# A change to a kernel

A Trainium2 kernel in raw Bass. Each change is traced through the code before it is run; then its result is given, and at the end why.

## The inputs

From the reference program:

~~~python
D_MODEL = 2048
BATCH = 1
SEQ = 256
DEPTH = 1
DEC_BATCH = 8
DEC_SEQ = 1
PAST_LEN = 2048
PAGE_SIZE = 128
EPS = 1e-6
MIX_WIDTH = D_MODEL
GLA_WIDTH = MIX_WIDTH // 2
GDN_WIDTH = MIX_WIDTH - GLA_WIDTH
GLA_HEADS = 4
GLA_DV = GLA_WIDTH // GLA_HEADS
GLA_DK = GLA_DV // 2
GLA_KW = GLA_HEADS * GLA_DK
GLA_GATE_RANK = 16
GLA_GATE_TEMP = 16.0
GDN_HEADS = 8
GDN_DV = GDN_WIDTH // GDN_HEADS
GDN_DK = GDN_DV
GDN_KW = GDN_HEADS * GDN_DK
GDN_VW = GDN_HEADS * GDN_DV
GDN_CONV_DIM = 2 * GDN_KW + GDN_VW
CONV_W = 4
CHUNK = 64
N_MEM = 256
XA_HEADS = 4
XA_HD = D_MODEL // XA_HEADS
D_FF = ((8 * D_MODEL + 767) // 768) * 256
IN_SIZES = (GLA_KW, GLA_KW, GLA_WIDTH, GLA_WIDTH, GLA_GATE_RANK, GDN_CONV_DIM, GDN_VW, GDN_HEADS, GDN_HEADS)
IN_COLS = sum(IN_SIZES)
kernel_name = "hybrid_gla_gdn_memory_decoder"
~~~

The reference program's inputs, by name, type and shape:

~~~text
x_prompt: float32 [1, 256, 2048]
x_sample: float32 [8, 1, 2048]
mem_prompt: float32 [1, 256, 2048]
cache_mem_k: float32 [1, 8, 256, 4, 512]
cache_mem_v: float32 [1, 8, 256, 4, 512]
state_gla: float32 [1, 8, 4, 128, 256]
state_gdn: float32 [1, 8, 8, 128, 128]
state_conv: float32 [1, 8, 3, 3072]
g_mix: float32 [1, 2048]
w_in: float32 [1, 2048, 7200]
gla_w_gate2: float32 [1, 16, 512]
gla_b_gate: float32 [1, 512]
gla_g_out: float32 [1, 256]
gdn_conv_w: float32 [1, 4, 3072]
gdn_a_log: float32 [1, 8]
gdn_dt_bias: float32 [1, 8]
gdn_g_out: float32 [1, 128]
w_out: float32 [1, 2048, 2048]
g_xattn: float32 [1, 2048]
g_mem: float32 [1, 2048]
xa_w_q: float32 [1, 2048, 2048]
xa_w_k: float32 [1, 2048, 2048]
xa_w_v: float32 [1, 2048, 2048]
xa_w_o: float32 [1, 2048, 2048]
g_ffn: float32 [1, 2048]
ffn_w_gate: float32 [1, 2048, 5632]
ffn_w_up: float32 [1, 2048, 5632]
ffn_w_down: float32 [1, 5632, 2048]
g_final: float32 [2048]
~~~

## The kernel

This version passes the check below. Parts that the changes do not touch are left out, as marked.

~~~python
from contextlib import ExitStack
import concourse.bass as bass
from concourse import mybir
F32 = mybir.dt.float32
R32 = mybir.dt.float32r
U32 = mybir.dt.uint32
ACT = mybir.ActivationFunctionType
ALU = mybir.AluOpType
AX_X = mybir.AxisListType.X
ds = bass.ds
P = 128
D = 2048
KT = D // P
T = 256
NB = 8
TT = T + NB
NC = T // P
EPS = 1e-6
GH, GDK, GDV = 4, 128, 256
HB = 8
RANK = 16
CT = 3 * HB
# ... lines 23 to 40 left out
class Phase:
    def __init__(self, name, slots, k, s0, u0, t0):
        self.name, self.slots, self.k, self.s0, self.u0, self.t0 = name, slots, k, s0, u0, t0
        self.down = k == DK_
        self.loops = slots // 2
# ... lines 46 to 48 left out
def plan():
    runs = [("strip", 1, KT), ("gdn", 12, KT), ("gla", 8, KT), ("r", 4, KT), ("z", 4, KT), ("w_out", 8, KT), ("x_q", 8, KT),
# ... lines 51 to 54 left out
    for name, slots, k in runs:
        out[name] = Phase(name, slots, k, s, u, t)
        s += slots
        u += 1 if name == "strip" else 2 * slots
        t += 1 if name == "strip" else slots if k == DK_ else 2 * slots
    return out
def build(nc, a, o):
    PH = plan()
    LAST = PH["dn1"]
    with ExitStack() as ctx:
# ... lines 65 to 69 left out
        def place(name, shape, dt, at=None):
            n = 4
            for d in shape[1:]:
                n *= d
            if at is None:
                at = Here.at
                Here.at += (n + 31) // 32 * 32
            return nc.alloc_sbuf_tensor_at(name, shape, dt, offset=at)
        cols = place("cols", [P, 87], F32)
        convw = place("convw", [P, CW * CT], F32)
        ident = place("ident", [P, P], F32)
        ones = place("ones", [P, P], F32)
        tri = place("tri", [P, P], F32)
        levels = place("levels", [P, LEVELS, P], F32)
        consts = place("consts", [P, 2], F32)
# ... lines 85 to 87 left out
        sq = place("sq", [P, 2, TT], F32)
# ... lines 89 to 96 left out
        act_hi = place("act_hi", [P, KT, TT], R32)
        act_lo = place("act_lo", [P, KT, TT], R32)
        M0 = Here.at
        cv = place("cv", [P, CT, TT], F32)
        gla = place("gla", [P, 32, TT], F32)
        S0 = Here.at
        strip = place("strip", [P, TT], F32)
        tail = place("tail", [P, 11, CT], F32)
        pre = place("pre", [P, 2, CW - 1 + TT], F32)
        G0 = Here.at
        cst = place("cst", [P, CT, 3 * NB], F32)
        cacc = place("cacc", [P, 2, TT], F32)
        B0 = Here.at
# ... lines 110 to 112 left out
        cwrows = place("cwrows", [CW * CT, P], F32, C0 + 512)
        crows = place("crows", [3 * NB, CT * P], F32, C0 + 1024)
        UNIT = 16 * P * 4
        gE = [place(f"gE{b}", [P, GH, T], F32, C0 + 4096 * b) for b in range(2)]
        gst = place("gst", [P, NB, GH, GDV], F32, C0 + UNIT)
        A1 = C0 + UNIT + 32768
        gq = [place(f"gq{b}", [P, GH, T], F32, A1 + 8192 * b) for b in range(2)]
        gk = [place(f"gk{b}", [P, GH, T], F32, A1 + 8192 * b + 4096) for b in range(2)]
        gb = place("gb", [P, GH, T], F32, A1 + 16384)
        gsc = place("gsc", [P, GH * NC, P], F32, A1 + 20480)
        gkd = place("gkd", [P, GH, T], F32, A1)
        gkdt = place("gkdt", [P, GH * NC, P], F32, A1 + 4096)
        gqd = place("gqd", [P, GH, P], F32, A1 + 8192)
        gs1 = place("gs1", [P, GH, GDV], F32, B0 + 8192)
# ... lines 127 to 133 stand in the diff
        ges = place("ges", [P, GH, NB], F32, G0)
        gqe = place("gqe", [P, GH, NB], F32, G0 + 128)
        gkq = place("gkq", [P, GH, NB], F32, G0 + 256)
        gks = place("gks", [P, GH, NB], F32, G0 + 384)
        gel = place("gel", [P, GH, 1], F32, G0 + 512)
        got = place("got", [P, 8, NB], F32, G0 + 544)
        U = place("U", [P, 16, P], F32, C0)
        Tm = place("Tm", [P, 16, P], F32, C0 + UNIT)
        Y = place("Y", [P, 16, P], F32, C0 + 2 * UNIT)
        Bt = place("Bt", [P, 16, P], F32, C0 + 3 * UNIT)
        Lt = place("Lt", [P, 16, P], F32, C0 + 4 * UNIT)
# ... lines 145 to 151 stand in the diff
        nw = place("nw", [P, HB, P], F32, B0 + 8192)
        bs1 = place("bs1", [P, HB, P], F32, B0 + 12288)
        uu = place("uu", [P, 16, P], F32, S0)
        bsf = place("bsf", [P, HB, P], F32, B0)
        urow = place("urow", [HB * NB, P], F32, B0 + 4096)
        sbc = place("sbc", [P, 2, NB * HB], F32, B0 + 4608)
        sdiag = place("sdiag", [NB, 2, NB, HB], F32, C0 + 8 * UNIT)
        skq = place("skq", [P, NB, HB], F32, C0 + 8 * UNIT + 512)
        su = place("su", [P, NB, HB], F32, B0 + 5888)
        so = place("so", [P, NB, HB], F32, B0 + 6144)
        skq2 = place("skq2", [P, NB, HB], F32, B0 + 6400)
        nsq = gla[:, 8:16, :]
# ... lines 164 to 180 left out
        sc_s = sq[:, 0, 0:2 * NB * XH].rearrange("p (m n) -> p m n", m=2)
        pT_s = sq[:, 0, 2 * NB * XH:4 * NB * XH].rearrange("p (m n) -> p m n", m=2)
        sc_b = sq[:, 0, 4 * NB * XH:4 * NB * XH + 2 * XH].rearrange("p (m h) -> p m h", m=2)
        p_s = sq[0:NB * XH, 1, 0:NM]
        window = sq[:, 0, 5 * NB * XH:7 * NB * XH - 1]
# ... lines 186 to 195 left out
        ps = ctx.enter_context(nc.psum_tensor("ps", [P, 8, 512], F32))
# ... lines 197 to 229 left out
        gla_done = sem("gla_done")
# ... lines 231 to 245 left out
        conv_done = sem("conv_done")
# ... lines 247 to 302 left out
        def products(pe, ph, i, u, hi, lo, k0=0):
            b, n = (ph.u0 + u) % 2, ph.u0 + 4 * i + u
            t = ph.t0 + ph.per * i + (u % 2 if ph.down else u)
            first = not ph.down or u < 2
            last = not ph.down or u >= 2
            if first:
                pe.wait_ge(acc_free, t + (3 if ph.narrow else 1))
            pe.wait_ge(lo_split, n + 1 + LO_CREDIT)
            kk = k0 + (DK_ * (u // 2) if ph.down else 0)
            for k in range(ph.k):
                for m, (w, v) in enumerate(((w_lo, hi), (w_hi, lo), (w_hi, hi))):
                    mm = pe.matmul(ps[:, acc(ph, u), 0:ph.cols], w[b][:, k, :], v[:, kk + k, 0:ph.cols],
                                   start=first and k == 0 and m == 0,
                                   stop=last and k == ph.k - 1 and m == 2)
            mm.then_inc(units_done, 1)
        def acc(ph, u):
            return (ph.t0 + (u % 2 if ph.down else u)) % 4
        def phase_pe(pe, ph, hi, lo):
            with pe.Fori(0, ph.loops) as i:
                for u in range(4):
                    products(pe, ph, i, u, hi, lo)
# ... lines 324 to 335 left out
        N = {}
# ... lines 337 to 346 left out
        def W(eng, name, n):
            eng.wait_ge(N[name], n)
# ... lines 349 to 352 left out
        def dve_take(dve):
            R = rstd[:, :]
            def residual(ph, i, u, base, gain):
                n = i * 2 + (u - 2) if ph.down else i * 4 + u
                tile_wait(dve, ph, i, u)
                dve.tensor_tensor(x[:, ds(n, 1), :], x[:, ds(n, 1), :], out_of(ph, u), ALU.add).then_inc(x_ready, 1)
                dve.wait_ge(x_ready, n + base + KT + 1)
                if gain is not None:
                    g = cols[:, ds(n + gain, 1)]
                    dve.tensor_scalar(act_hi[:, ds(n, 1), :], x[:, ds(n, 1), :], g, None, ALU.mult).then_inc(x_split, 1)
                    dve.wait_ge(x_split, n + base + 1)
                    dve.scalar_tensor_tensor(out=act_lo[:, ds(n, 1), :], in0=x[:, ds(n, 1), :], scalar=g,
                                             in1=act_hi[:, ds(n, 1), :], op0=ALU.mult, op1=ALU.subtract)\
                       .then_inc(acc_free, 1)
            def scaled(dst, r):
                def f(ph, i, u):
                    tile_wait(dve, ph, i, u)
                    dve.tensor_tensor(dst[:, ds(i * 4 + u, 1), 0:ph.cols], out_of(ph, u), r, ALU.mult)\
                       .then_inc(acc_free, 1)
                return f
            def gdn(ph, i, u):
# ... lines 374 to 376 left out
                dve.wait_ge(conv_done, i * 4 + u + 1)
                dve.tensor_tensor(pre[:, b, 3:3 + TT], out_of(ph, u), R, ALU.mult).then_inc(acc_free, 1)
                dve.wait_ge(acc_free, ph.t0 + n + 1 + ACC_CREDIT)
                for j in range(CW):
                    w = convw[:, ds(n + j * CT, 1)]
                    for dst, src in ((cacc[:, b, 0:T], pre[:, b, j:j + T]),
                                     (cacc[:, b, T:TT], cst[:, ds(n, 1), j * NB:(j + 1) * NB] if j < CW - 1
# ... lines 384 to 391 left out
            def gate_up(half):
                def f(ph, i, u):
# ... lines 394 to 405 left out
                    dve.tensor_copy(ff_hi[:, ds(n, 1), :], f_s[:, b, :]).then_inc(gate_in, 1)
                    dve.wait_ge(gate_in, 2 * c + 2)
                    dve.tensor_tensor(ff_lo[:, ds(n, 1), :], f_s[:, b, :], ff_hi[:, ds(n, 1), :], ALU.subtract)\
                       .then_inc(ff_split, 1)
                return f
            def down(last):
                def f(ph, i, u):
# ... lines 413 to 416 left out
                    ins = dve.tensor_tensor(x[:, ds(n, 1), :], x[:, ds(n, 1), :], out_of(ph, u), ALU.add)
# ... lines 418 to 421 left out
        G2 = [a["gla_w_gate2"][0], a["gla_b_gate"][0]]
# ... lines 423 to 427 left out
        def heads_of(bank):
            return ps[:, bank, :].rearrange("p (u t) -> p u t", u=4)
# ... lines 430 to 435 left out
        def _(sp):
# ... lines 437 to 440 left out
                sp.dma_start(grows[r0:r0 + n, :], src.rearrange("(r p) -> r p", p=P)).then_inc(rows_landed, 16)
            sp.dma_start(cwrows[:, :], a["gdn_conv_w"][0].rearrange("j (t p) -> (j t) p", p=P)).then_inc(rows_landed, 16)
            sp.dma_start(crows[:, :], a["state_conv"][0].rearrange("b j c -> (b j) c")).then_inc(crows_landed, 16)
# ... lines 444 to 450 stand in the diff
            def stream(name):
                ph = PH[name]
                with sp.Fori(0, ph.loops) as i:
                    for j in range(2):
# ... lines 455 to 460 stand in the diff
                load(sp, PH["w_out"], 0, j)
            sp.wait_ge(units_done, PH["w_out"].u0 + UNIT_CREDIT)
            sp.dma_start(gst[:, :, :, :], a["state_gla"][0].rearrange("b h k v -> k b h v")).then_inc(N["sstate_landed"], 16)
            W(sp, "tails_copied", 3)
            sp.dma_start(o["conv_p"][0, 0].rearrange("j (t p) -> (j t) p", p=P), tails[0:3 * CT, 0, :]).then_inc(tails_out, 16)
            for b in range(NB):
                sp.dma_start(o["conv_s"][0][b, CW - 2].rearrange("(t p) -> t p", p=P),
                             tails[(b % 4) * CT:(b % 4 + 1) * CT, 1 + b // 4, :]).then_inc(tails_out, 16)
# ... lines 469 to 483 left out
            def rest(name, first):
                ph = PH[name]
                if first:
                    with sp.Fori(1, ph.loops) as i:
# ... lines 488 to 496 left out
            def key_cache(b, h):
                sp.dma_start(kc[h][:, :, :], a["cache_mem_k"][0][ds(b, 1), :, h, :].rearrange("o (m p) d -> p (o m) d", p=P))\
                  .then_inc(kc_landed[h], 16)
            def store_rows(dst, c0, n):
                return sp.dma_start(o[dst][0, 0].rearrange("(c p) h d -> p c (h d)", p=P)[:, :, ds(c0, n)],
                                    vm[:, :, ds(c0, n)])
            for name, b0 in (("mem_k", 0), ("mem_v", NB // 2)):
# ... lines 504 to 517 left out
                with sp.Fori(1, ph.loops) as i:
# ... lines 519 to 551 left out
        def _(pool):
# ... lines 553 to 571 left out
            def squares(k, waits, src, width):
# ... lines 573 to 578 left out
                with pool.Fori(0, KT // 2) as i:
                    for b in range(2):
                        n = i * 2 + b
                        waits(n)
                        pool.tensor_tensor(sq[:, b, 0:width], src[:, ds(n, 1), 0:width], src[:, ds(n, 1), 0:width],
                                           ALU.mult).then_inc(sq_ready, 1)
                        pool.wait_ge(sq_ready, n + base + 1)
                        pool.tensor_tensor(ssq[:, 0:width], ssq[:, 0:width], sq[:, b, 0:width], ALU.add)\
# ... lines 587 to 623 left out
            with pool.Fori(0, KT // 2) as i:
                for b in range(2):
                    n = i * 2 + b
                    W(pool, "m_turned", n + 1)
                    pool.tensor_copy(mt[b], mrows[:, :, ds(i * 2 * P + b * P, P)]).then_inc(mt_ready, 1)
                    pool.wait_ge(m_squared, n + 1 + 2)
                    pool.wait_ge(ssq_ready, n + 2 * KT)
                    pool.tensor_tensor(ssq[:, 0:NM], ssq[:, 0:NM], sq[:, b, 0:NM], ALU.add).then_inc(ssq_ready, 1)
            with pool.Fori(0, KT // 2) as i:
                for b in range(2):
                    pool.wait_ge(acc_free, i * 2 + (PH["mem_k"].t0 + b + 1 + ACC_CREDIT))
                    pool.tensor_copy(kT[:, ds(i * 2 + b, 1), :], vt[b]).then_inc(k_kept, 1)
# ... lines 636 to 640 left out
        def _(pe):
            def turn(dst, src):
                return pe.transpose(dst, src, ident[0:src.shape[0], 0:src.shape[0]])
            def sum_squares(k, width):
                pe.wait_ge(ssq_ready, KT * k)
                pe.matmul(ps[:, 7, 0:width], ones[:, :], ssq[:, 0:width], start=True, stop=True).then_inc(sum_ready, 1)
# ... lines 647 to 649 left out
            turn(ps[:, 4, P:P + CW * CT], cwrows[:, :])
            pe.wait_ge(crows_landed, 16)
            for t in range(CT):
# ... lines 653 to 660 left out
                    turn(ps[:, W4 + k % 4, c * P:(c + 1) * P], xrows[:, c, k * P:(k + 1) * P])
                turn(ps[:, W4 + k % 4, T:TT], xsrow[:, k * P:(k + 1) * P]).then_inc(x_turned, 1)
            pe.wait_ge(x_taken, KT)
# ... lines 664 to 670 stand in the diff
            for c in range(NC):
                turn(ps[:, 0, c * P:(c + 1) * P], strip[:, c * P:(c + 1) * P])
            turn(ps[0:NB, 0, 2 * P:3 * P], strip[:, T:TT])
            pe.wait_ge(conv_done, CT + 2)
            for g, (j0, nj) in enumerate(((0, 3), (3, 4), (7, 4))):
                mm = turn(ps[0:nj * CT, 1, g * P:(g + 1) * P], tail[:, j0:j0 + nj, :].rearrange("p j t -> p (j t)"))
            mm.then_inc(N["turned"], 1)
            pe.wait_ge(scalars_landed, 16 * 3)
            for h in range(GH):
                mm = pe.matmul(ps[:, 4 + h, 0:TT], w2[:, h * P:(h + 1) * P], strip[0:RANK, :], start=True, stop=True)
            mm.then_inc(N["gla_pre"], 1)
            W(pe, "gdn_g", 1)
            for c in range(NC):
                pe.matmul(ps[:, 2, c * HB:(c + 1) * HB], tri[:, :], sm(G_)[:, :, c], start=True, stop=True)
                mm = pe.matmul(ps[:, 2, (2 + c) * HB:(3 + c) * HB], ones[:, :], sm(G_)[:, :, c], start=True, stop=True)
# ... lines 686 to 688 left out
            for n in range(NC * 8):
                c, t = n // 8, n % 8
                mm = turn(unit_ps(4, n), gla[:, 8 + t, c * P:(c + 1) * P])
            mm.then_inc(N["gla_turned"], 1)
            for l in range(LEVELS):
                qs, ks = (gla[:, 0:GH, :], gla[:, GH:2 * GH, :]) if l == 0 else (gq[l % 2], gk[l % 2])
# ... lines 695 to 707 left out
            for t in range(8):
                mm = turn(ps[0:NB, 2 + t // 4, (t % 4) * P:(t % 4 + 1) * P], gla[:, 8 + t, T:TT])
            mm.then_inc(N["gla_turned"], 1)
            W(pe, "gla_tok", 8)
            for h in range(GH):
                pe.matmul(ps[:, h // 2, (h % 2) * GDV:(h % 2 + 1) * GDV], gkdt[:, 2 * h, :],
                          gvt[:, 0, h * GDV:(h + 1) * GDV], start=True, stop=True)
# ... lines 715 to 723 left out
            for h in range(GH):
                mm = pe.matmul(ps[:, h // 2, (h % 2) * GDV:(h % 2 + 1) * GDV], gkdt[:, 2 * h + 1, :],
                               gvt[:, 1, h * GDV:(h + 1) * GDV], start=True, stop=True)
# ... lines 727 to 730 left out
            pe.matmul(ps[:, 4, 0:GH * NB], ones[:, :], gkq[:, :, :].rearrange("p h b -> p (h b)"), start=True, stop=True)
            for b in range(NB):
# ... lines 733 to 739 left out
                bank = (0, 2, 6)[b % 3]
                for m in range(2):
                    mm = pe.matmul(ps[:, bank + m, :], ident[0:NB, b:b + 1].broadcast_to([NB, P]),
# ... lines 743 to 776 stand in the diff
                    tok = slice(c * P, (c + 1) * P)
                    at_n = slice(n * P, (n + 1) * P)
                    pe.matmul(ps[:, b0, at_n], sm(G_)[:, h, c:c + 1].broadcast_to([P, P]), tri[:, :], start=True, stop=True)
                    pe.matmul(ps[:, b0 + 1, at_n], sm(BETA)[:, h, c:c + 1].broadcast_to([P, P]), ident[:, :],
                              start=True, stop=True)
                    pe.matmul(ps[:, b0 + 2, at_n], cv[:, 8 + h, tok], cv[:, 8 + h, tok], start=True, stop=True)
                    mm = pe.matmul(ps[:, b0 + 3, at_n], cv[:, 8 + h, tok], cv[:, h, tok], start=True, stop=True)
# ... lines 784 to 827 left out
            for m in range(2):
                pe.matmul(ps[:, 2, m * 64:(m + 1) * 64], ones[0:NB, :],
                          sdiag[:, m, :, :].rearrange("p b h -> p (b h)"), start=True, stop=True)
            pe.matmul(ps[:, 2, 2 * 64:3 * 64], ones[:, :], skq[:, :, :].rearrange("p b h -> p (b h)"), start=True, stop=True)
            def on_state(b):
                for h in range(HB):
                    n = b * HB + h
                    mm = pe.matmul(ps[:, 3, 2 * n:2 * n + 2], bst[:, b, h, :], cv[:, h:h + 9:8, T + b],
# ... lines 836 to 848 left out
            for g in range(2):
                W(pe, "gdn_e3", g + 1)
                for n in range(4):
                    h = 4 * g + n
                    pe.matmul(unit_ps(4 + g, n), bs1[:, h, :], cv[:, h, P:T], start=True, stop=False)
# ... lines 854 to 866 left out
            for g in range(16):
# ... lines 868 to 874 left out
                if g == 3:
                    W(pe, "norm_sq", 2)
                    for t in range(HB):
                        if t >= 4:
                            W(pe, "norm_rb", GH + 1 + t - 3)
                        pe.matmul(ps[:, (0, 1, 2, 7)[t % 4], 0:TT], ones[:, :], nsq[:, t, :], start=True, stop=True)\
                          .then_inc(N["norm_sum"], 1)
# ... lines 882 to 967 left out
            phase_pe(pe, PH["x_o"], ow_hi, ow_lo)
            sum_squares(4, TT)
            for half in range(2):
                pe.wait_ge(acc_free, PH[f"gu{half}"].t0 + ACC_CREDIT)
                phase_pe(pe, PH[f"gu{half}"], act_hi, act_lo)
                pe.wait_ge(ff_split, HALF_K * (half + 1))
                phase_pe(pe, PH[f"dn{half}"], ff_hi, ff_lo)
# ... lines 975 to 986 left out
        MX, SUM, REC = 0, 1, 2
        SCALE = XD ** -0.5
        @block.scalar
        def _(act):
            def split(ph, i, u):
                split_hi(act, ph, i, u)
            def rms(k, width, n):
                act.wait_ge(sum_ready, k)
                act_link(act, act.activation(rstd[:, 0:width], ps[:, 7, 0:width], ACT.Ln, scale=1.0 / n,
                                             bias=consts[:, 0:1]))
                act.activation(rstd[:, 0:width], rstd[:, 0:width], ACT.Exp, scale=-0.5).then_inc(rstd_ready, 1)
            def none(ph, i, u):
                pass
            def gdn_take(ph, i, u):
                n = i * 4 + u
# ... lines 1002 to 1007 stand in the diff
                    v = gla[:, ds(i * 4 + (16 + t0 + u), 1), :]
                    act.activation(v, v, ACT.Silu).then_inc(N["silu_g"], 1)
                return f
# ... lines 1011 to 1014 left out
            def memory_squares(i, u):
                W(act, "m_turned", i * 4 + u + 1 + 2)
                act.wait_ge(ssq_ready, i * 4 + (u + 2 * KT - 1))
                act.activation(sq[:, u % 2, 0:NM], ps[:, W4 + u % 2, 0:NM], ACT.Square).then_inc(m_squared, 1)
            def run(name, take, nxt, before=None):
                ph = PH[name]
                with act.Fori(0, ph.loops - 1) as i:
                    for u in range(4):
                        if before is not None:
                            before(i, u)
                        split(ph, i, u + 2) if u < 2 else split(ph, i + 1, u - 2)
                        take(ph, i, u)
                i = ph.loops - 1
                for u in range(4):
                    if before is not None:
                        before(i, u)
                    if u < 2:
                        split(ph, i, u + 2)
                    elif nxt is not None:
                        split(PH[nxt], 0, u - 2)
                    take(ph, i, u)
            act.wait_ge(dve_credit, 1)
            act.wait_ge(cols_turned, 1)
            split(PH["strip"], 0, 0)
            split(PH["gdn"], 0, 0)
            act.wait_ge(consts_ready, 1)
# ... lines 1041 to 1047 stand in the diff
            act.wait_ge(scalars_landed, 16 * 3)
            W(act, "scalars", 1)
            act_link(act, act.activation(sm(SP_), sm(TMP), ACT.Exp, scale=-1.0))
            act_link(act, act.activation(sm(SP_), sm(SP_), ACT.Ln, bias=c1))
            act.activation(sm(EB), sm(DB), ACT.Exp, scale=-1.0)
            act.activation(sm(EAL)[:, :, 0], alog[:, :], ACT.Exp).then_inc(N["scalars"], 1)
            act.wait_ge(N["turned"], 1)
            for g, rows in enumerate((3 * CT, 4 * CT, 4 * CT)):
                act.activation(tails[0:rows, g, :], ps[0:rows, 1, g * P:(g + 1) * P], ACT.Copy).then_inc(N["tails_copied"], 1)
            W(act, "gla_dec", 1)
            act_link(act, act.activation(gaz[:, :, :], gaz[:, :, :], ACT.Exp, scale=-1.0))
            act.activation(gaz[:, :, :], gaz[:, :, :], ACT.Ln, bias=c1).then_inc(N["gla_exp"], 1)
            W(act, "gdn_scal", 1)
            act.activation(sm(EG1), sm(GC), ACT.Exp)
            act.activation(sm(KD), sm(GD), ACT.Exp)
            act.activation(sm(EGL), sm(GL), ACT.Exp).then_inc(N["gdn_scal"], 1)
            W(act, "gla_la", 1)
            act.activation(ges[:, :, :], gz[:, :, T:TT], ACT.Exp).then_inc(N["gla_bgate"], 1)
            for l in range(1, LEVELS):
                W(act, "gla_dec", l + 1)
                act.activation(gE[l % 2][:, :, :], gE[l % 2][:, :, :], ACT.Exp).then_inc(N["gla_exp"], 1)
# ... lines 1069 to 1076 left out
            act.activation(gE[0][:, :, :], gE[0][:, :, :], ACT.Exp)
            act.activation(gE[1][:, :, 0:P], gb[:, :, P:T], ACT.Exp)
            act.activation(gel[:, :, :], gb[:, :, T - 1:T], ACT.Exp).then_inc(N["gla_exp"], 1)
# ... lines 1080 to 1089 left out
            for b in range(NB):
                W(act, "gla_smm", b + 1)
                for h in range(GH):
# ... lines 1093 to 1125 stand in the diff
                    if l == 2:
                        act.wait_ge(N["state_out"], 32)
                    act.activation(Y[:, 4 * g:4 * g + 4, :], heads_of(g), ACT.Copy).then_inc(N["y_copied"], 1)
            act.wait_ge(N["state_out"], 32)
            for g in range(2):
                W(act, "gdn_f1", g + 1)
                act.activation(nw[:, 4 * g:4 * g + 4, :], heads_of(g), ACT.Copy, scale=-1.0)
                act.activation(uu[:, 8 * g:8 * g + 8:2, :], heads_of(2 + g), ACT.Copy).then_inc(N["gdn_e1"], 1)
            for g in range(2):
                W(act, "gdn_f2", g + 1)
                act.activation(bs1[:, 4 * g:4 * g + 4, :], heads_of(4 + g), ACT.Copy)
                act.activation(cv[:, 4 * g:4 * g + 4, 0:P], heads_of(6 + g), ACT.Copy).then_inc(N["gdn_e2"], 1)
# ... lines 1138 to 1145 left out
            act.activation(nsq, cv[:, 0:8, :], ACT.Square).then_inc(N["norm_sq"], 1)
            for t in range(HB):
                W(act, "norm_sum", GH + t + 1)
                act.activation(nsq[:, t, :], ps[:, (0, 1, 2, 7)[t % 4], 0:TT], ACT.Ln, bias=consts[:, 0:1], scale=1.0 / P)\
                   .then_inc(N["norm_rb"], 1)
            W(act, "norm_rb", GH + 1 + HB)
            act.activation(nsq, nsq, ACT.Exp, scale=-0.5).then_inc(N["norm_rb"], 1)
            act.wait_ge(o_gated, 1)
            for c in range(4):
                if c == 2:
                    W(act, "gdn_surow", 16)
                act.activation(ow_hi[:, 4 * c:4 * c + 4, :], gla[:, 16 + 4 * c:20 + 4 * c, :], ACT.Copy).then_inc(o_hi, 1)
# ... lines 1158 to 1161 left out
            run("w_out", none, "x_q")
            rms(2, TT, D)
            run("x_q", none, "mem_k", memory_squares)
# ... lines 1165 to 1167 left out
            def sample_queries(b0):
                def f(i, u):
                    if u == 0:
                        act.wait_ge(s_kept, i + b0 + 1)
                        act.activation(qc_hi[:, :].unsqueeze(2), q[:, :, ds(i + (T + b0), 1)], ACT.Copy).then_inc(qc_ready, 1)
                return f
            def rows(b0):
                def f(ph, i, u):
# ... lines 1176 to 1180 left out
                    act.activation(vm[:, :, ds(i * 4 * P + u * P, P)],
# ... lines 1182 to 1184 left out
            run("mem_k", rows(0), "mem_v", sample_queries(0))
            run("mem_v", rows(NB // 2), "x_o", sample_queries(NB // 2))
            def exponentials(h):
                W(act, "att_max", h + 1)
                for c in range(NC):
                    ins = act.activation(pr[:, h, c * NM:(c + 1) * NM], ps[:, h, c * NM:(c + 1) * NM], ACT.Exp, scale=SCALE,
                                         bias=small[:, MX, 2 * h + c:2 * h + c + 1],
                                         accum_out=small[:, SUM, 2 * h + c:2 * h + c + 1])
                ins.then_inc(N["att_exp"], 1)
            def first_values(b):
                act.wait_ge(vc_landed[b % 2], 16 * (b // 2 + 1))
                W(act, "s_pT", 1)
                for h in range(XH):
                    v = vc[b % 2][:, 0, h * XD:(h + 1) * XD]
                    act.activation(v, v, ACT.Copy, scale=pT_s[:, 0, b * XH + h:b * XH + h + 1]).then_inc(v_first, 1)
            W(act, "s_sm", 1)
            act.activation(p_s, ps[0:32, 4, 0:NM], ACT.Exp, scale=SCALE, bias=small[0:32, MX, 12:13],
# ... lines 1202 to 1215 left out
            run("x_o", none, "gu0")
            rms(4, TT, D)
            run("gu0", gate_take, "dn0")
            run("dn0", none, "gu1")
            run("gu1", gate_take, "dn1")
            run("dn1", none, None)
# ... lines 1222 to 1228 left out
        def _(dve):
# ... lines 1230 to 1234 left out
            def run(name, take, nxt):
                ph = PH[name]
                with dve.Fori(0, ph.loops - 1) as i:
                    for u in range(4):
                        take(ph, i, u)
                        split(ph, i, u + 2) if u < 2 else split(ph, i + 1, u - 2)
                i = ph.loops - 1
                for u in range(4):
                    take(ph, i, u)
                    if u < 2:
                        split(ph, i, u + 2)
                    elif nxt is not None:
                        split(PH[nxt], 0, u - 2)
# ... lines 1248 to 1253 left out
            dve.memset(strip[:, 0:1], 0.0).then_inc(units_done, UNIT_CREDIT)
            dve.memset(strip[:, 1:2], 0.0).then_inc(lo_split, LO_CREDIT)
            dve.memset(strip[:, 2:3], 0.0).then_inc(acc_free, ACC_CREDIT)
            dve.memset(strip[:, 3:4], 0.0).then_inc(conv_done, 2)
# ... lines 1258 to 1263 stand in the diff
            dve.memset(strip[:, 5:6], 0.0).then_inc(N["s_dot"], 2)
            dve.memset(strip[:, 6:7], 0.0).then_inc(N["kv_copied"], 2)
            dve.memset(small[:, :, :], 0.0).then_inc(dve_credit, 1)
            dve.wait_ge(cols_turned, 1)
            dve.tensor_copy(cols[:, :], ps[:, 4, 0:87]).then_inc(cols_ready, 1)
            dve.tensor_copy(convw[:, :], ps[:, 4, P:P + CW * CT]).then_inc(cols_ready, 1)
# ... lines 1270 to 1274 left out
            for k in range(KT):
# ... lines 1276 to 1278 left out
                halves_of(k, src, GAIN_MIX, act_hi, act_lo, x_taken)
            split(PH["strip"], 0, 0)
# ... lines 1281 to 1283 left out
            tile_wait(dve, PH["strip"], 0, 0)
            dve.tensor_tensor(strip[:, :], ps[:, 0, 0:TT], rstd[:, :], ALU.mult).then_inc(acc_free, 1)
            split(PH["gdn"], 0, 1)
# ... lines 1287 to 1293 stand in the diff
            for dst, c0 in ((DA, 112), (DB, 120)):
                dve.tensor_copy(sm(dst)[:, :, 0:2], ps[:, 0, 0:256].rearrange("p (c h) -> p h c", h=P)[:, c0:c0 + HB, :])
                ins = dve.tensor_copy(sm(dst)[0:NB, :, 2], ps[0:NB, 0, 2 * P + c0:2 * P + c0 + HB])
# ... lines 1297 to 1324 left out
            link(dve.tensor_scalar(gla[:, 0:GH, :], gla[:, 0:GH, :], GDK ** -0.5, None, ALU.mult))
            for h in range(GH):
                for c in range(NC):
                    tok = slice(c * P, (c + 1) * P)
                    ins = dve.tensor_tensor_scan(gb[:, h, tok], ones[:, :], gz[:, h, tok], 0.0, ALU.mult, ALU.add)
# ... lines 1330 to 1357 left out
            for l in range(1, LEVELS):
# ... lines 1359 to 1365 left out
                dve.tensor_tensor(halves(gq[l % 2][:, :, :], m)[:, :, :, 1, :], halves(gla[:, 0:GH, 0:T], m)[:, :, :, 1, :],
                                  e[:, :, :, 1, :], ALU.mult)
                dve.tensor_tensor(halves(gk[l % 2][:, :, :], m)[:, :, :, 0, :],
                                  halves(gla[:, GH:2 * GH, 0:T], m)[:, :, :, 0, :],
# ... lines 1370 to 1377 left out
            dve.tensor_tensor(gkd[:, :, :], gla[:, GH:2 * GH, 0:T], gE[0][:, :, :], ALU.mult)
            dve.tensor_tensor(gqd[:, :, :], gla[:, 0:GH, P:T], gE[1][:, :, 0:P], ALU.mult).then_inc(N["gla_dec"], 1)
            W(dve, "gla_bgate", 1)
            dve.tensor_tensor(gqe[:, :, :], gla[:, 0:GH, T:TT], ges[:, :, :], ALU.mult)
            dve.tensor_tensor(gkq[:, :, :], gla[:, 0:GH, T:TT], gla[:, GH:2 * GH, T:TT], ALU.mult)
            dve.tensor_copy(gks[:, :, :], gla[:, GH:2 * GH, T:TT]).then_inc(N["gla_qe"], 1)
            W(dve, "gla_mm", 1)
            for m in range(2):
                ins = dve.tensor_copy(gla[:, 4 * m:4 * m + 4, 0:P], heads_of(4 + m))
            ins.then_inc(N["gla_out"], 1)
            W(dve, "gla_mm", 2)
            for m in range(2):
                ins = dve.tensor_copy(gla[:, 4 * m:4 * m + 4, P:T], heads_of(6 + m))
            ins.then_inc(N["gla_out"], 1)
            W(dve, "gla_s", 1)
            for h in range(GH):
                ins = dve.scalar_tensor_tensor(out=gsf[:, h, :], in0=gs1[:, h, :], scalar=gel[:, h, :],
                                               in1=ps[:, h // 2, (h % 2) * GDV:(h % 2 + 1) * GDV], op0=ALU.mult, op1=ALU.add)
            ins.then_inc(N["gla_out"], 1)
            for b in range(NB):
                W(dve, "gla_bc", b + 1)
                W(dve, "gla_sc", b + 1)
                bank = (0, 2, 6)[b % 3]
                for h in range(GH):
                    ins = dve.scalar_tensor_tensor(out=gst[:, b, h, :],
                                                   in0=ps[:, bank + h // 2, (h % 2) * GDV:(h % 2 + 1) * GDV],
# ... lines 1404 to 1407 left out
            link(dve.tensor_tensor(got[:, :, :].rearrange("p (h e) b -> p h e b", e=2),
                                   gla[:, 8:16, T:TT].rearrange("p (h e) b -> p h e b", e=2),
                                   ps[:, 4, 0:32].rearrange("p (h b) -> p h b", h=GH).unsqueeze(2).broadcast_to([P, GH, 2, NB]),
# ... lines 1411 to 1421 stand in the diff
                return v.rearrange("p (h c) d -> p h c d", c=2)
            for g in range(4):
                W(dve, "gdn_turned", g + 1)
# ... lines 1425 to 1442 left out
            dve.tensor_tensor(cv[:, 0:HB, P:T], cv[:, 0:HB, P:T], EG[:, :, :], ALU.mult)
# ... lines 1444 to 1453 left out
            dve.tensor_tensor(skq[:, :, :], on_samples(cv[:, 0:8, T:TT]), on_samples(cv[:, 8:16, T:TT]), ALU.mult)\
               .then_inc(N["gdn_sx"], 1)
            def gla_gate(p):
                for j in (2 * p, 2 * p + 1):
                    ins = dve.scalar_tensor_tensor(out=gla[:, j, :], in0=gla[:, j, :],
                                                   scalar=cols[:, GAIN_GLA + j % 2:GAIN_GLA + j % 2 + 1], in1=nsq[:, p, :],
                                                   op0=ALU.mult, op1=ALU.mult)
                link(ins)
                v = gla[:, 16 + 2 * p:18 + 2 * p, :]
                dve.tensor_tensor(v, v, gla[:, 2 * p:2 * p + 2, :], ALU.mult).then_inc(gla_gated, 1)
# ... lines 1464 to 1469 left out
            for l in range(2, LEVELS):
# ... lines 1471 to 1479 left out
                if l < 2 + GH:
                    W(dve, "norm_rb", GH + 1)
                    W(dve, "silu_g", 16)
                    gla_gate(l - 2)
            for g in range(2):
                W(dve, "gdn_f4", g + 1)
                dve.tensor_copy(cv[:, 4 * g:4 * g + 4, P:T], heads_of(4 + g)).then_inc(N["gdn_e4"], 1)
# ... lines 1487 to 1495 left out
            link(dve.tensor_tensor(su[:, :, :], on_samples(cv[:, 16:24, T:TT]), su[:, :, :], ALU.subtract))
# ... lines 1497 to 1499 left out
            dve.tensor_tensor(on_samples(cv[:, 0:8, T:TT]), so[:, :, :], skq2[:, :, :], ALU.add).then_inc(N["gdn_sval"], 1)
# ... lines 1501 to 1516 left out
            dve.tensor_tensor(gla[:, 24:32, :], gla[:, 24:32, :], cv[:, 0:8, :], ALU.mult).then_inc(o_gated, 1)
# ... lines 1518 to 1529 left out
            def query_and_memory(ph, i, u):
# ... lines 1531 to 1535 left out
                dve.tensor_scalar(ow_hi[:, ds(n, 1), 0:NM], src, g, None, ALU.mult).then_inc(N["m_ready"], 1)
# ... lines 1537 to 1541 left out
            def memory_and_scores(b0):
                def f(ph, i, u):
# ... lines 1544 to 1558 left out
                    if u == 3:
                        W(dve, "s_dot", i * 4 + (4 * b0 + u + 1 + 2))
                        dve.tensor_copy(sc_s[:, :, ds(i * 4 + 4 * b0, 4)], sc_b).then_inc(s_kept, 1)
# ... lines 1562 to 1650 left out
~~~

## The check

Each version is built for the chip and then run in the instruction-level simulator with its race detector on. The run must end, and the outputs must be finite and agree with the reference within bounds. A version can fail by a data race, a semaphore race, a deadlock, NaN or inf, wrong values, a read of memory that it has not written, or a refusal by the build. The simulator fills memory that was never written with NaN and refuses most reads of bytes that still belong to an earlier tile. The race detector takes semaphore waits and drains, with what follows from them, as order. Queue order serves between TensorE's matmuls and transposes, except in the row-tile case below; on another engine it does not order a compute instruction's write after an earlier compute instruction's read, whatever the distance. It also counts as data races, when nothing orders them, two engines on one PSUM bank and 32-partition quadrant, reads included; two matmuls from different row tiles of one tiling mode into one bank and quadrant; and two Pool instructions in which different Q7 cores both read or both write the same 16 partitions, the cores being counted from each operand's start partition. A wait on an engine's compute instruction covers its earlier compute instructions. Most reads of SBUF or PSUM bytes last written under another tensor's name are refused, padding included.

## Change 1, to the kernel above

~~~diff
--- before.py
+++ after.py
@@ -127,7 +127,7 @@
         gsf = place("gsf", [P, GH, GDV], F32, B0 + 12288)
         gz = place("gz", [P, GH, TT], F32, B0)
         gaz = place("gaz", [P, GH, TT], F32, B0 + 4224)
-        w2 = place("w2", [RANK, GH * GDK], F32, B0 + 8448)
+        w2 = place("w2", [RANK, GH * GDK], F32, G0)
         tails = place("tails", [4 * CT, 3, P], F32, B0 + 10496)
         gvt = place("gvt", [P, NC, GH * GDV], F32, B0)
         gvrow = place("gvrow", [NB, GH * GDV], F32, A1 + 12288)
@@ -145,7 +145,7 @@
         QK = place("QK", [P, 16, P], F32, C0 + 5 * UNIT)
         ktok = place("ktok", [P, 16, P], F32, C0 + 6 * UNIT)
         vb = place("vb", [P, 16, P], F32, C0 + 7 * UNIT)
-        sqb = place("sqb", [P, 16, TT], F32, A1)
+        rlen = place("rlen", [P, 16, TT], F32, B0 - 8 * TT)
         bst = place("bst", [P, NB, HB, P], F32, C0 + UNIT)
         EG = place("EG", [P, HB, P], F32, B0)
         kbg = place("kbg", [P, HB, P], F32, B0 + 4096)
@@ -444,7 +444,6 @@
             sp.dma_start(xrows[:, :, :], a["x_prompt"][0].rearrange("(c p) d -> p c d", p=P)).then_inc(xrows_landed, 16)
             sp.dma_start(xsrow[:, :], a["x_sample"].rearrange("b s d -> (b s) d")).then_inc(xrows_landed, 16)
             load(sp, PH["strip"], 0, 0)
-            sp.dma_start(w2[:, :], G2[0]).then_inc(scalars_landed, 16)
             sp.dma_start(dtb[:, :], a["gdn_dt_bias"][0].partition_broadcast(P)).then_inc(scalars_landed, 16)
             sp.dma_start(alog[:, :], a["gdn_a_log"][0].partition_broadcast(P)).then_inc(scalars_landed, 16)
             sp.dma_start(o["conv_s"][0][:, 0:CW - 2, :], a["state_conv"][0][:, 1:CW - 1, :]).then_inc(outs, 16)
@@ -455,6 +454,8 @@
                         load(sp, ph, i, j)
             stream("gdn")
             stream("gla")
+            sp.wait_ge(conv_done, CT + 2)
+            sp.dma_start(w2[:, :], G2[0]).then_inc(scalars_landed, 16)
             stream("r")
             stream("z")
             for j in range(2):
@@ -664,7 +665,14 @@
             sum_squares(1, TT)
             products(pe, PH["strip"], 0, 0, act_hi, act_lo)
             phase_pe(pe, PH["gdn"], act_hi, act_lo)
-            phase_pe(pe, PH["gla"], act_hi, act_lo)
+            ph = PH["gla"]
+            with pe.Fori(0, ph.loops) as i:
+                for u in range(4):
+                    products(pe, ph, i, u, act_hi, act_lo)
+                    W(pe, "gdn_sq", i * 4 + u + 1)
+                    W(pe, "gdn_ln", i * 4 + u + 1)
+                    pe.matmul(ps[:, 4 + u % 2, 0:TT], ones[:, :], sq[:, u % 2, :], start=True, stop=True)\
+                      .then_inc(N["gdn_sum"], 1)
             phase_pe(pe, PH["r"], act_hi, act_lo)
             phase_pe(pe, PH["z"], act_hi, act_lo)
             pe.wait_ge(acc_free, PH["w_out"].t0 + ACC_CREDIT)
@@ -743,34 +751,31 @@
                                    gvrow[:, m * 512:(m + 1) * 512], start=True, stop=True)
                 mm.then_inc(N["gla_bc"], 1)
             W(pe, "gla_srow", NB)
-            for t in range(16):
-                W(pe, "gdn_sq", t // 4 + 1)
-                if t >= 4:
-                    W(pe, "gdn_ln", t - 3)
-                pe.matmul(ps[:, t % 4, 0:TT], ones[:, :], sqb[:, t, :], start=True, stop=True).then_inc(N["gdn_sum"], 1)
-            W(pe, "norm_sq", 1)
-            for t in range(GH):
-                pe.matmul(ps[:, 4 + t, 0:TT], ones[:, :], nsq[:, 2 * t, :], start=True, stop=False)
-                pe.matmul(ps[:, 4 + t, 0:TT], ones[:, :], nsq[:, 2 * t + 1, :], start=False, stop=True)\
-                  .then_inc(N["norm_sum"], 1)
             W(pe, "gdn_normed", 4)
             for g in range(4):
                 if g >= 2:
                     W(pe, "gdn_ktok", g - 1)
                     W(pe, "gdn_vb", g - 1)
                 if g == 1:
-                    W(pe, "norm_rb", GH)
+                    pe.wait_ge(gla_done, 1)
                 for t in range(2):
                     for n in range(4):
                         h, c = 2 * g + n // 2, n % 2
                         mm = turn(ps[:, 4 * (g % 2) + t, n * P:(n + 1) * P], cv[:, 8 + 8 * t + h, c * P:(c + 1) * P])
                 mm.then_inc(N["gdn_turned"], 1)
+            W(pe, "norm_sq", 1)
+            for t in range(GH):
+                bank = (2, 3, 6, 7)[t]
+                pe.matmul(ps[:, bank, 0:TT], ones[:, :], nsq[:, 2 * t, :], start=True, stop=False)
+                pe.matmul(ps[:, bank, 0:TT], ones[:, :], nsq[:, 2 * t + 1, :], start=False, stop=True)\
+                  .then_inc(N["norm_sum"], 1)
             for g in range(4):
                 if g >= 2:
                     W(pe, "gdn_lt", g - 1)
                 else:
                     W(pe, "gdn_ktok", g + 3)
                     W(pe, "gdn_vb", g + 3)
+                    W(pe, "norm_rb", 2 * g + 2)
                 b0 = 4 * (g % 2)
                 for n in range(4):
                     h, c = 2 * g + n // 2, n % 2
@@ -1002,6 +1007,13 @@
                 act.wait_ge(conv_ready, 4 * n + 4)
                 act.activation(tail[:, :, ds(n, 1)], pre[:, u % 2, T:T + 11].unsqueeze(2), ACT.Copy)
                 act.activation(cv[:, ds(n, 1), :], cacc[:, u % 2, :], ACT.Silu).then_inc(conv_done, 1)
+            def length_squares(i, u):
+                W(act, "gdn_sum", i * 4 + u + 1)
+                act.activation(sq[:, u % 2, :], cv[:, ds(i * 4 + u, 1), :], ACT.Square).then_inc(N["gdn_sq"], 1)
+            def length_log(ph, i, u):
+                W(act, "gdn_sum", i * 4 + u + 1 + 2)
+                act.activation(rlen[:, ds(i * 4 + u, 1), :], ps[:, 4 + u % 2, 0:TT], ACT.Ln, bias=consts[:, 0:1])\
+                   .then_inc(N["gdn_ln"], 1)
             def output_gate(t0):
                 def f(ph, i, u):
                     act.wait_ge(acc_free, ph.t0 + 4 * i + u + 1 + ACC_CREDIT)
@@ -1041,7 +1053,9 @@
             rms(1, TT, D)
             split(PH["gdn"], 0, 1)
             run("gdn", gdn_take, "gla")
-            run("gla", none, "r")
+            run("gla", length_log, "r", length_squares)
+            W(act, "gdn_ln", KT + 2)
+            act.activation(rlen[:, :, :], rlen[:, :, :], ACT.Exp, scale=-0.5).then_inc(N["gdn_ln"], 1)
             run("r", output_gate(0), "z")
             run("z", output_gate(8), None)
             c1 = consts[:, 1:2]
@@ -1093,33 +1107,23 @@
                     ins = act.activation(gst[:, b, h, :], gst[:, b, h, :], ACT.Copy, scale=ges[:, h, b:b + 1])
                 ins.then_inc(N["gla_sc"], 1)
             W(act, "gla_bc", NB)
-            for t in range(4):
-                act.activation(sqb[:, 4 * t:4 * t + 4, :], cv[:, 4 * t:4 * t + 4, :], ACT.Square).then_inc(N["gdn_sq"], 1)
             act.wait_ge(gla_done, 1)
             act.activation(nsq, gla[:, 0:8, :], ACT.Square).then_inc(N["norm_sq"], 1)
-            for t in range(16):
-                W(act, "gdn_sum", t + 1)
-                act.activation(sqb[:, t, :], ps[:, t % 4, 0:TT], ACT.Ln, bias=consts[:, 0:1]).then_inc(N["gdn_ln"], 1)
-            for t in range(GH):
-                W(act, "norm_sum", t + 1)
-                act.activation(nsq[:, t, :], ps[:, 4 + t, 0:TT], ACT.Ln, bias=consts[:, 0:1], scale=1.0 / GDV)\
-                   .then_inc(N["norm_rb"], 1)
-            for t in range(4):
-                W(act, "gdn_ln", 4 * t + 4)
-                act.activation(sqb[:, 4 * t:4 * t + 4, :], sqb[:, 4 * t:4 * t + 4, :], ACT.Exp, scale=-0.5)\
-                   .then_inc(N["gdn_ln"], 1)
-            W(act, "norm_rb", GH)
-            act.activation(nsq[:, 0:GH, :], nsq[:, 0:GH, :], ACT.Exp, scale=-0.5).then_inc(N["norm_rb"], 1)
-            W(act, "gdn_normed", 4)
             for g in range(4):
                 W(act, "gdn_turned", g + 1)
                 act.activation(ktok[:, 4 * g:4 * g + 4, :], heads_of(4 * (g % 2)), ACT.Copy).then_inc(N["gdn_ktok"], 1)
+            for t in range(GH):
+                W(act, "norm_sum", t + 1)
+                act.activation(nsq[:, t, :], ps[:, (2, 3, 6, 7)[t], 0:TT], ACT.Ln, bias=consts[:, 0:1], scale=1.0 / GDV)\
+                   .then_inc(N["norm_rb"], 1)
             for g in range(4):
                 W(act, "gdn_dmin", g + 1)
                 W(act, "gdn_pair", g + 1)
                 act.activation(EG[:, 2 * g:2 * g + 2, :],
                                ps[:, 4 * (g % 2), :].rearrange("p (h c t) -> p h c t", h=2, c=2)[:, :, 1, :], ACT.Exp)
                 act.activation(QK[:, 4 * g:4 * g + 4, :], QK[:, 4 * g:4 * g + 4, :], ACT.Exp).then_inc(N["gdn_dexp"], 1)
+            W(act, "norm_rb", GH)
+            act.activation(nsq[:, 0:GH, :], nsq[:, 0:GH, :], ACT.Exp, scale=-0.5).then_inc(N["norm_rb"], 1)
             for l in range(2, LEVELS):
                 for g in range(4):
                     W(act, "y_done", 4 * (l - 2) + g + 1)
@@ -1258,6 +1262,8 @@
             dve.memset(strip[:, 4:5], 0.0).then_inc(m_taken, 2)
             dve.memset(strip[:, 10:11], 0.0).then_inc(m_squared, 2)
             dve.memset(strip[:, 11:12], 0.0).then_inc(s_kept, 1)
+            dve.memset(strip[:, 12:13], 0.0).then_inc(N["gdn_sum"], 2)
+            dve.memset(strip[:, 13:14], 0.0).then_inc(N["gdn_ln"], 2)
             dve.memset(strip[:, 7:8], 0.0).then_inc(N["m_turned"], 2)
             dve.memset(strip[:, 8:9], 0.0).then_inc(N["kv_turned"], 2)
             dve.memset(strip[:, 9:10], 0.0).then_inc(k_kept, 2)
@@ -1287,7 +1293,16 @@
             run("gdn", gdn, "gla")
             run("gla", scaled(gla, rstd[:, :]), "r")
             run("r", scaled(gla[:, 16:24, :], rstd[:, :]), "z")
+            def lengths(t):
+                v = cv[:, 4 * t:4 * t + 4, :]
+                dve.scalar_tensor_tensor(out=v, in0=v, scalar=P ** -0.5 if t < 2 else 1.0, in1=rlen[:, 4 * t:4 * t + 4, :],
+                                         op0=ALU.mult, op1=ALU.mult).then_inc(N["gdn_normed"], 1)
+            W(dve, "gdn_ln", KT + 2 + 1)
+            lengths(0)
+            lengths(1)
             run("z", scaled(gla[:, 24:32, :], rstd[:, :]), None)
+            lengths(2)
+            lengths(3)
             def b3(v, n):
                 return v.unsqueeze(1).broadcast_to([P, n, P])
             W(dve, "turned", 1)
@@ -1411,11 +1426,6 @@
                                    ALU.mult))
             dve.tensor_tensor(gla[:, 0:8, T:TT], got[:, :, :], ps[:, 5, 0:64].rearrange("p (j b) -> p j b", b=NB), ALU.add)\
                .then_inc(gla_done, 1)
-            for t in range(4):
-                W(dve, "gdn_ln", 16 + t + 1)
-                v = cv[:, 4 * t:4 * t + 4, :]
-                dve.scalar_tensor_tensor(out=v, in0=v, scalar=P ** -0.5 if t < 2 else 1.0, in1=sqb[:, 4 * t:4 * t + 4, :],
-                                         op0=ALU.mult, op1=ALU.mult).then_inc(N["gdn_normed"], 1)
             def of_units(k, g):
                 return sm(k)[:, 2 * g:2 * g + 2, 0:2].unsqueeze(3).broadcast_to([P, 2, 2, P])
             def four(v):
~~~

### Trace

1. The diff in order.
 - `w2` moves from B0+8448 to G0.
 - `sqb` at A1 goes; `rlen` [P,16,TT] appears at `B0 - 8 * TT`.
 - SP issues the `w2` load after `stream("gla")`, behind `conv_done`.
 - PE's gla phase gains a ones-matmul per unit into bank 4+u%2, with `gdn_sq`, `gdn_ln`, `gdn_sum`.
 - PE loses the 16 length sums; the norm sums move after the turns, into banks 2, 3, 6, 7; new waits on `gla_done` and `norm_rb`.
 - ACT gains `length_squares`, `length_log` and one Exp over `rlen`; it loses the `sqb` work, and its norm Ln and Exp move.
 - DVE gains two credits of 2, and `lengths(t)` around phase z replaces the later loop.

2. Bytes of the new placements. TT = 264, so 8*TT = 2112 = `cacc` (2*264*4). `cst` is 24*24*4 = 2304, so `rlen` starts exactly at `cacc` and covers B0-2112 to B0+14784 (16896 bytes). `w2` needs 512*4 = 2048 bytes and stays inside `cst`. The old tenants of B0 reach B0+16384 (`gsf`), so `rlen` asks for no more room. What else holds B0 during gdn and gla is in left-out lines; the printed B0 names (`gz`, `gaz`, `tails`, `gvt`, `EG` and later ones) are all first written after phase z.

3. `w2` over `cst`: can the DMA land while the convolution still reads `cst`? `conv_done` starts at 2 and gets one per Silu, 24 in all, so `CT + 2` = 26 is the last one. That Silu waits `conv_ready` 4n+4 = 96, after DVE's last convolution step. The reads are done. `scalars_landed` still totals 48, and PE and ACT wait for all 48. `ges` and `gqe` later overwrite G0: `ges` waits `gla_la`, which lies behind the decay chain that starts with `gla_pre`, the reader of `w2`. SP cannot stall for ever: its wait stands behind all the gla loads, and the last gdn units need no load that SP issues after it.

4. The gla loop on PE and ACT, n = 4i+u.
 - n=0: ACT waits `gdn_sum` ≥ 1 (credit 2), squares `cv` tile 0 into `sq[0]`, `gdn_sq`=1. It splits unit 2, which may need unit 0 finished; PE issues products 0 before waiting. PE sees `gdn_sq` 1 and `gdn_ln` 2, sums into bank 4, `gdn_sum`=3. ACT's Ln waits 3, then `gdn_ln`=3.
 - n=2: ACT waits `gdn_sum` ≥ 3, so matmul 0 has read `sq[0]`; PE waits `gdn_ln` ≥ 3, so Ln 0 has read bank 4.
 - n=15: ACT's Square waits 16, PE's waits are 16 and 16, `gdn_sum`=18, Ln waits 18, `gdn_ln`=18.
 Units are split two ahead, so products n never need a split that sits behind Ln n. No cycle.

5. Can another increment meet these waits? PE's first `gdn_sum` increment needs ACT's Square, which needs the memset's credit; ACT's first `gdn_ln` increment needs PE, which needed that credit. The memset comes first on every schedule. Columns 12 and 13 of `strip` are initialisation bytes, overwritten later like columns 0 to 11.

6. ACT squares `cv` that ACT itself wrote: is there an order? DVE's `dve.wait_ge(conv_done, i * 4 + u + 1)` at n=23 asks 24, so Silu 0 to 21 are complete; DVE then feeds `conv_ready`, on which ACT waits for its last Silu. Tiles 0 to 15 are therefore ordered before any Square.

7. `rlen` tiles 0 and 1 overwrite `cacc`, read by ACT's Silu. Ln 0 waits `gdn_sum` ≥ 3; that matmul waited for ACT's first Square, which follows the last Silu on ACT. A wait on an engine's compute instruction covers its earlier compute instructions, so the write is ordered. `sq` was used by Pool earlier; `rms(1, ...)` on ACT waits `sum_ready`, which sits behind all of Pool's additions. Later Pool squares wait on x after w_out, well past these matmuls.

8. PSUM: gla products use banks 0 to 3, sums banks 4 and 5, rms bank 7. Banks 4 and 5 were last read by DVE before `pe.wait_ge(x_taken, KT)`. The next PE writes there are `gla_pre` at 4+h. ACT's Ln 15 precedes ACT's later r and z splits, and PE waits on `lo_split`, DVE's product of those splits; so Ln 15 is ordered. The Trainium skill's PSUM page makes reader against writer in one bank and quadrant a collision; none occurs here. A 264-column fp32 output is 1056 bytes, inside one bank.

9. Exp and lengths. ACT waits `gdn_ln` 18, runs Exp in place, and the count becomes 19. DVE waits `KT + 2 + 1` = 19 before `lengths(0)`. ACT reaches Exp before run r, and DVE asks after run r, so nothing waits in a ring. Four `gdn_normed` increments meet PE's wait of 4. The 2-D/3-D mix of `rlen[:, ds(...), :]` against `ps[...]` matches the form of `cv[:, ds(n, 1), :]` against `cacc[:, u % 2, :]`.

10. Who overwrites `rlen` while `lengths(3)` may still read? ACT writes `tails` (B0+10496) after `W(act, "scalars", 1)`. The DVE copies of DA/DB that precede that count follow `lengths(3)`, although the increment line itself is left out. ACT adds to `scalars` only after this wait, so the first count must come from another engine, by the copies most plausibly DVE. DVE's own `gz` and `gaz` come after the `gla_pre` stage, and DVE's own wait on its DA/DB copies lies between. This is the least visible order, but it hangs together.

11. Turns and norm. g=0 writes banks 0 and 1; `gla_srow` NB covers DVE's reads of the broadcast banks. g=1 writes 4 and 5 after `gla_done`, DVE's last read there. g=2 and 3 wait `gdn_ktok` and `gdn_vb`. Norm sums go to 2, 3, 6, 7, whose last readers were those broadcast reads. ACT does ktok 1 to 4, then Ln; PE has issued the sums before the pair loop. Pair g=0 (banks 0 to 3) waits ktok 3, vb 3, `norm_rb` 2: banks 2 and 3 read. g=1 waits 4, 4, `norm_rb` 4: banks 6 and 7 read. No cycle.

12. Ln t writes `nsq[t]` while sums read 2t and 2t+1. Ln 1 writes tile 1, read by sum 0; Ln 3 writes tile 3, read by sum 1; each is past. Exp waits `norm_rb` 4 and makes 5; `gla_gate` waits GH+1 = 5, after DVE's pair work that ACT's dmin loop needs. The removed ACT wait on `gdn_normed` guarded `sqb` reads, now gone. `ktok` at C0+6 UNIT lies over `gqd`, `gk1` and `gvrow`; ACT has `gla_bc` NB, `gla_done` and `gdn_turned` before it writes. `vb` over `gb` and `gsc` comes after `gdn_turned`, behind the PE readers of `gsc`, and ACT's reads of `gb` carry `gla_exp`.

13. Values: the sums, the eps bias, the -0.5 Exp and the P**-0.5 factor are unchanged, and no printed step needs unnormalised q or k after z. The riskiest access is ACT's `tails` write over `rlen`, closed by `W(act, "scalars", 1)`. Nothing printed fails, so the forecast is a pass; the remaining risk is an unseen tenant of B0.

Verdict before the run: it passes the check (chance of passing: 82 in 100).

### Result

The version passed the check.

## Why change 1 passed

A near version read memory that it had not written, or went out of bounds:

~~~text
RuntimeError: Attempt to read data for sbuf tensor w2_98 (id: 55) accessed memory that's potentially conflicting with
  - rlen_116 (line 77, 
~~~

From that version to this one:

~~~diff
--- before.py
+++ after.py
@@ -128,5 +128,5 @@
         gz = place("gz", [P, GH, TT], F32, B0)
         gaz = place("gaz", [P, GH, TT], F32, B0 + 4224)
-        w2 = place("w2", [RANK, GH * GDK], F32, B0 + 8448)
+        w2 = place("w2", [RANK, GH * GDK], F32, G0)
         tails = place("tails", [4 * CT, 3, P], F32, B0 + 10496)
         gvt = place("gvt", [P, NC, GH * GDV], F32, B0)
@@ -445,5 +445,4 @@
             sp.dma_start(xsrow[:, :], a["x_sample"].rearrange("b s d -> (b s) d")).then_inc(xrows_landed, 16)
             load(sp, PH["strip"], 0, 0)
-            sp.dma_start(w2[:, :], G2[0]).then_inc(scalars_landed, 16)
             sp.dma_start(dtb[:, :], a["gdn_dt_bias"][0].partition_broadcast(P)).then_inc(scalars_landed, 16)
             sp.dma_start(alog[:, :], a["gdn_a_log"][0].partition_broadcast(P)).then_inc(scalars_landed, 16)
@@ -456,4 +455,6 @@
             stream("gdn")
             stream("gla")
+            sp.wait_ge(conv_done, CT + 2)
+            sp.dma_start(w2[:, :], G2[0]).then_inc(scalars_landed, 16)
             stream("r")
             stream("z")
@@ -756,4 +757,6 @@
                     W(pe, "gdn_ktok", g - 1)
                     W(pe, "gdn_vb", g - 1)
+                if g == 1:
+                    pe.wait_ge(gla_done, 1)
                 for t in range(2):
                     for n in range(4):
~~~

It could most easily have broken at `w2`. `rlen` spans B0-2112 to B0+14784 per partition, and the old `w2` at B0+8448 to B0+10496 lies inside it: `rlen` tile 10 starts at exactly B0+8448, and `w2` ends within tile 11.

In the near version `w2` is loaded early. `length_log` then writes `rlen` during the gla phase, and after phase z PE reads `w2[:, h * P:(h + 1) * P]` for `gla_pre`. The message names that pair, `w2_98` and `rlen_116`. The rule comes from the check and the message: most reads of SBUF or PSUM bytes last written under another tensor's name are refused, and this one was.

Here `w2 = place("w2", [RANK, GH * GDK], F32, G0)` puts its 2048 bytes into `cst` (2304 bytes), below `rlen`. `cst` is still needed by the convolution, so the load moves behind `sp.wait_ge(conv_done, CT + 2)`. The credit of 2 plus 24 Silus makes 26, and the last Silu waits `conv_ready` 96, after the last convolution step. PE's wait for `16 * 3` on `scalars_landed` still includes this load, so `w2` has landed before the matmul. The new address with the early load is not run.

On a chip. No chip run of this version is shown, and a pass in the simulator leaves that open.

The trace in hindsight. The forecast was right. Steps 2 and 3 decided it: `w2` fits `cst`, and 26 on `conv_done` is the last Silu. Step 2 gave `rlen` its right span but did not set the old `w2` range against it, so the reason for the move went unstated, and step 13 named `tails` as the riskiest access instead. Steps 2, 7, 8, 10 and 11 rested partly on left-out lines: other tenants of B0, Pool's waits, the splits, the `scalars` increment, the `gla_srow` increment. The pass settles those doubts for the simulator.

To carry over. When a new long-lived buffer is laid over scratch space, list every tensor whose bytes it covers, including one loaded early and read late; if such a tensor moves into another's space, its load must wait for the last reader there.
